# A change to a kernel

A Trainium2 kernel in raw Bass. Each change is traced through the code before it is run; then its result is given, and at the end why.

## The inputs

From the reference program:

~~~python
D_MODEL = 2048
BATCH = 1
SEQ = 256
DEPTH = 2
Q_BLOCK = 128
ROPE_THETA = 500000.0
ROPE_FRACTION_DENOM = 4
NORM_EPS = 1e-6
A_HEADS = 4
A_QK_DIM = 64
A_V_DIM = 128
B_HEADS = 4
B_HEAD_DIM = 128
IDX_HEADS = 8
IDX_DIM = 64
IDX_TOPK_MAX = 256
C_HEADS = 8
C_NOPE_DIM = 128
C_ROPE_DIM = 64
C_QK_DIM = C_NOPE_DIM + C_ROPE_DIM
C_V_DIM = 128
C_KV_RANK = 512
N_BRANCHES = 3
A_OUT = A_HEADS * A_V_DIM
B_OUT = B_HEADS * B_HEAD_DIM
C_OUT = C_HEADS * C_V_DIM
MIX_WIDTH = A_OUT + B_OUT + C_OUT
IN_WIDTHS = (
    A_HEADS * 2 * A_QK_DIM,
    A_HEADS * 2 * A_QK_DIM,
    A_OUT,
    B_HEADS * B_HEAD_DIM,
    B_HEAD_DIM,
    B_HEAD_DIM,
    IDX_HEADS * IDX_DIM,
    IDX_DIM,
    IDX_HEADS,
    C_HEADS * C_QK_DIM,
    C_KV_RANK,
    C_ROPE_DIM,
    N_BRANCHES * D_MODEL,
)
IN_WIDTH = sum(IN_WIDTHS)
D_FF = ((8 * D_MODEL + 3 * 256 - 1) // (3 * 256)) * 256
kernel_name = 'hybrid_gated_diff_dsa_mla_block'
_drawn_inputs = setup_inputs
def setup_inputs(seed: int = 0) -> dict:
    key = jax.random.key(seed)
    ks = jax.random.split(key, 20)
    def nrm(k, shape, scale):
        return jax.random.normal(k, shape, jnp.float32) * scale
    def gain(k, n):
        return 1.0 + 0.02 * jax.random.normal(k, (DEPTH, n), jnp.float32)
    return {
        'x': nrm(ks[0], (BATCH, SEQ, D_MODEL), 1.0),
        'attn_norm': gain(ks[1], D_MODEL),
        'w_in': nrm(ks[2], (DEPTH, D_MODEL, IN_WIDTH), D_MODEL ** -0.5),
        'a_q_norm': gain(ks[3], A_QK_DIM),
        'a_k_norm': gain(ks[4], A_QK_DIM),
        'a_lambda': nrm(ks[5], (DEPTH, 4, A_QK_DIM), 0.1),
        'a_sub_norm': gain(ks[6], A_V_DIM),
        'b_q_norm': gain(ks[7], B_HEAD_DIM),
        'b_k_norm': gain(ks[8], B_HEAD_DIM),
        'idx_k_norm': gain(ks[9], IDX_DIM),
        'c_q_norm': gain(ks[10], C_QK_DIM),
        'c_kv_norm': gain(ks[11], C_KV_RANK),
        'w_kv_b': nrm(ks[12], (DEPTH, C_KV_RANK, C_HEADS * (C_NOPE_DIM + C_V_DIM)), C_KV_RANK ** -0.5),
        'c_k_norm': gain(ks[13], C_QK_DIM),
        'w_branch': nrm(ks[14], (DEPTH, MIX_WIDTH, D_MODEL), MIX_WIDTH ** -0.5),
        'w_out': nrm(ks[15], (DEPTH, D_MODEL, D_MODEL), D_MODEL ** -0.5),
        'ffn_norm': gain(ks[16], D_MODEL),
        'w_gate_up': nrm(ks[17], (DEPTH, D_MODEL, 2 * D_FF), D_MODEL ** -0.5),
        'w_down': nrm(ks[18], (DEPTH, D_FF, D_MODEL), D_FF ** -0.5),
    }
def setup_inputs(seed=0):
    import zlib
    import numpy as np
    out = dict(_drawn_inputs(seed))
    spreads = {}
    factors = {'attn_norm': 3.419,
     'a_q_norm': 8.0,
     'a_k_norm': 8.0,
     'a_sub_norm': 7.711,
     'b_q_norm': 8.0,
     'b_k_norm': 8.0,
     'idx_k_norm': 6.831,
     'c_q_norm': 8.0,
     'c_kv_norm': 8.0,
     'c_k_norm': 8.0,
     'ffn_norm': 2.701}
    for name, (base, spread) in spreads.items():
        noise = np.random.default_rng([zlib.crc32(name.encode()), seed]).standard_normal(out[name].shape)
        drawn = base * np.exp(spread * noise) if base else spread * noise
        out[name] = __import__('jax').numpy.asarray(drawn.astype(out[name].dtype))
    for name, factor in factors.items():
        out[name] = (out[name] * factor).astype(out[name].dtype)
    return out
~~~

## The kernel

This version passes the check below. Parts that the changes do not touch are left out, as marked.

~~~python
import math
from contextlib import ExitStack, contextmanager
import numpy as np
import concourse.bass as bass
from concourse import mybir
from concourse.alu_op_type import AluOpType as ALU
F32 = mybir.dt.float32
F32R = mybir.dt.float32r
ACT = mybir.ActivationFunctionType
AX = mybir.AxisListType.X
ds = bass.ds
P = 128
SEQ, D, DEPTH = 256, 2048, 2
NT = SEQ // P
KT = D // P
A_HEADS, A_QK, A_V = 4, 64, 128
B_HEADS, B_DIM = 4, 128
I_HEADS, I_DIM = 8, 64
C_HEADS, C_NOPE, C_ROPE, C_V, C_RANK = 8, 128, 64, 128, 512
C_QK = C_NOPE + C_ROPE
# ... lines 21 to 24 left out
W_COLS = [2 * A_HEADS * A_QK, 2 * A_HEADS * A_QK, A_HEADS * A_V, B_HEADS * B_DIM, B_DIM, B_DIM,
          I_HEADS * I_DIM, I_DIM, I_HEADS, C_HEADS * C_QK, C_RANK, C_ROPE]
AQ, AK, AV, BQ, BK, BV, IQ, IK, IW, CQ, CKV, CKR, GATES = [sum(W_COLS[:n]) for n in range(len(W_COLS) + 1)]
N = 512
# ... lines 29 to 37 left out
B_KV = B_A + A_HEADS
B_C = B_KV + 1
B_BR = B_C + C_HEADS
# ... lines 41 to 44 left out
assert 0 < STUB <= N and C_HEADS + A_HEADS == NG and NF % 2 == 1
G_A, G_KV, G_C, ACT_GROUPS = B_A, B_A + A_HEADS, B_A + A_HEADS + NC, B_A + NG + NC
# ... lines 47 to 51 left out
MOVES = [(q, i) for q in range(4) for i in range(4)]
# ... lines 53 to 55 left out
ROT = {"a": A_QK // 4, "b": B_DIM // 4, "c": C_ROPE}
ROPE_AT = {"a": 0, "b": 2 * ROT["a"], "c": 2 * (ROT["a"] + ROT["b"])}
ROPE_W = 2 * sum(ROT.values())
GAINS = [("a_q_norm", A_QK), ("a_q_norm", A_QK), ("a_k_norm", A_QK), ("a_k_norm", A_QK), ("a_sub_norm", A_V),
         ("b_q_norm", B_DIM), ("b_k_norm", B_DIM), ("idx_k_norm", I_DIM), ("c_q_norm", C_QK), ("c_k_norm", C_QK)]
GA, _, _, _, GSUB, GBQ, GBK, GIK, GCQ, GCK, G_W = [sum(w for _, w in GAINS[:n]) for n in range(len(GAINS) + 1)]
# ... lines 62 to 70 left out
class Steps:
    def __init__(self, eng, sem, mark):
        self.eng, self.sem, self.mark, self.base, self.n = eng, sem, mark, 0, 0
    def hold(self):
        self.eng.sem_inc(self.mark, 1)
    def __call__(self, ins, wait=True):
        self.n += 1
        ins.then_inc(self.sem, 1)
        if wait:
            self.eng.wait_ge(self.sem, self.base + self.n)
    @contextmanager
    def turn(self, i, count, stride):
        base, n = self.base, self.n
        self.base, self.n = base + n + i * stride, 0
        yield
        assert 0 < self.n < stride, (self.n, stride)
        self.eng.sem_inc(self.sem, stride - self.n)
        self.base, self.n = base, n + count * stride
def hybrid_trunk(nc, x, attn_norm, w_in, a_q_norm, a_k_norm, a_lambda, a_sub_norm, b_q_norm, b_k_norm,
# ... lines 90 to 94 left out
    with ExitStack() as ctx:
        def sb(name, shape, dt=F32):
            return ctx.enter_context(nc.sbuf_tensor(name, shape, dt))
        def sem(name):
            return ctx.enter_context(nc.semaphore(name))
# ... lines 100 to 106 left out
        arena = sb("arena", [P, NT * (GATES + C_HEADS * (C_NOPE + C_V))])
        nat = sb("nat", [P, NT, N])
        tmp = sb("tmp", [P, 1024])
# ... lines 110 to 128 left out
        rsum = sb("rsum", [P, 2, NT])
        krot = sb("krot", [P, NT, C_ROPE])
        rck = sb("rck", [P, NT, C_HEADS])
        proj = arena[:, 0:NT * GATES].rearrange("p (t n) -> p t n", t=NT)
        kv = arena[:, NT * GATES:].rearrange("p (t h n) -> p t h n", t=NT, h=C_HEADS)
# ... lines 134 to 140 stand in the diff
            return small[:, a:a + n]
        qk_n = part(0, 512)
        iq_t, ik_t = part(1024, SEQ), part(1536, SEQ)
        bq_t = proj[:, :, BQ:BQ + 2 * SEQ]
        bq_turned = part(0, NT * N).rearrange("p (q k t s) -> p q k t s", q=4, k=4, t=NT)
        ik_rows = part(1792, NT * P).rearrange("p (t n) -> p t n", t=NT)
        rope_q = part(2048, 2 * NT * C_ROPE).rearrange("p (f t n) -> p f t n", f=2, t=NT)
        qr_all = proj[:, :, IQ:IQ + C_HEADS * C_ROPE]
        kr_all = proj[:, :, AK:AK + C_HEADS * C_ROPE]
        s_sb = part(2304, 2 * KEYS).rearrange("p (m n) -> p m n", m=2)
        c_nope = (part(0, 4 * SEQ).rearrange("p (a n) -> p a n", a=2), proj[:, :, AV:AV + 2 * SEQ])
        c_rope = ((part(1024, 2 * SEQ).rearrange("p (c n) -> p c n", c=2), part(1024, 4 * SEQ).rearrange("p (c n) -> p c n", c=2)),
# ... lines 153 to 159 stand in the diff
        turned, placed = part(2048, NT * N), part(1024, NT * N).rearrange("p (k s) -> p k s", k=4)
        ao_placed = arena[:, NT * GATES:NT * GATES + NT * N].rearrange("p (k s) -> p k s", k=4)
        spare = arena[:, NT * GATES:].rearrange("p (a n) -> p a n", n=NT * N)
        pre_turned, ak_turned = spare[:, 0], part(0, NT * N)
        ckv_placed, aq_t, ak_t = [spare[:, a].rearrange("p (k s) -> p k s", k=4) for a in (1, 2, 3)]
# ... lines 165 to 169 left out
        raw_landed = [sem(f"raw_landed{s}") for s in range(RING)]
        hi_ready, unit_done = sem("hi_ready"), sem("unit_done")
        lo_ready = sem("lo_ready")
        act_emptied, dve_emptied = sem("act_emptied"), sem("dve_emptied")
        attn_landed, const_landed, gains_landed = sem("attn_landed"), sem("const_landed"), sem("gains_landed")
        stored = [sem(f"stored{j}") for j in range(NC)]
        x_ready = [sem(f"x_ready{j}") for j in range(NC)]
        rope_landed = sem("rope_landed")
        half_t, half_hi, half_lo, gcol_out = sem("half_t"), sem("half_hi"), sem("half_lo"), sem("gcol_out")
        zeros_ready, top_rows, top_added = sem("zeros_ready"), sem("top_rows"), sem("top_added")
        pool_const, gcol_t, gains_free = sem("pool_const"), sem("gcol_t"), sem("gains_free")
        dve_step, dve_mark = sem("dve_step"), sem("dve_mark")
        var_ready, root_ready = sem("var_ready"), sem("root_ready")
        rx_ready, rs_ready = sem("rx_ready"), sem("rs_ready")
        gnow_ready = sem("gnow_ready")
        x_t, x_hi, x_lo = sem("x_t"), sem("x_hi"), sem("x_lo")
        m_rows, m_t, m_hi, m_lo = sem("m_rows"), sem("m_t"), sem("m_hi"), sem("m_lo")
        ckv_t, ckv_hi, ckv_lo = sem("ckv_t"), sem("ckv_hi"), sem("ckv_lo")
        ao_rows, ao_t, ao_hi, ao_lo = sem("ao_rows"), sem("ao_t"), sem("ao_hi"), sem("ao_lo")
        i_staged, i_t, i_sb, i_scored, i_relu, i_summed = (sem("i_staged"), sem("i_t"), sem("i_sb"),
                                                           sem("i_scored"), sem("i_relu"), sem("i_summed"))
        lam_dots, lam_exp = sem("lam_dots"), sem("lam_exp")
        head = {h: {n: sem(f"{h}_{n}") for n in ("staged", "qk_t", "qk_sb", "scored", "maxed", "exped", "p_ready",
                                                  "p_t", "p_sb", "o_done", "o_hi", "o_out")} for h in "abc"}
        gate_saved = sem("gate_saved")
        gate_back = [sem(f"gate_back{r}") for r in range(3)]
        gate_open = sem("gate_open")
        m_turned, m_placed = sem("m_turned"), sem("m_placed")
# ... lines 198 to 204 stand in the diff
        r_kv = rs[:, 72:74]
        block = ctx.enter_context(nc.Block())
        def units(l, blk):
            return l * (BLOCKS * UB) + blk * UB
        def lo_count(n, m):
            return n + (m + 1 + RING)
        def bank(pair, t=None, n=N):
            return acc[:, 2 * pair:2 * pair + 2, 0:n] if t is None else acc[:, 2 * pair + t, 0:n]
        @block.sync
        def _(sp):
# ... lines 215 to 226 left out
            def load_gain(l, i):
                at, (name, width) = sum(w for _, w in GAINS[:i]), GAINS[i]
                sp.dma_start(gains[:, at:at + width],
# ... lines 230 to 234 left out
            for l in range(DEPTH):
# ... lines 236 to 254 left out
                for c in range(0, A_HEADS):
# ... lines 256 to 260 left out
                for c in range(0, C_HEADS):
                    n = units(l, B_C) + c * UB
                    for m in range(UB):
                        unit(n, m, win, l, m, GATES + A_HEADS * N + c * N)
# ... lines 265 to 290 left out
        def _(pool):
# ... lines 292 to 301 left out
            def place(dst, blocks, moves=MOVES):
                dst = dst.rearrange("p k (t i s) -> p k t i s", t=NT, i=4)
                src = blocks.rearrange("p (k q t s) -> p k q t s", k=4, q=4, t=NT)
                for q, i in moves:
                    ins = pool.tensor_copy(dst[32 * q:32 * q + 32, :, :, i], src[32 * i:32 * i + 32, :, q])
                return ins
# ... lines 308 to 314 left out
            for l in range(DEPTH):
                pool.wait_ge(aq_rows, l + 1)
                place(aq_t, pre_turned).then_inc(a_placed, 1)
                pool.wait_ge(ckv_rows, l + 1)
                place(ckv_placed, pre_turned).then_inc(ckv_t, 1)
                pool.wait_ge(ak_rows, l + 1)
                place(ak_t, ak_turned).then_inc(a_placed, 1)
                for i in range(2):
                    probs_cols(head["a"], l * A_HEADS + i + 1, 0)
# ... lines 324 to 326 left out
                    for i in range(4):
                        ins = pool.tensor_copy(bq_cols[32 * q:32 * q + 32, :, :, i],
                                               bq_turned[32 * i:32 * i + 32, q].rearrange("p (a e) t s -> p a (e t) s", a=2))
                ins.then_inc(b_placed, 1)
# ... lines 331 to 360 stand in the diff
                    place(placed, turned, MOVES[:6] if j == NC - 1 else MOVES).then_inc(m_placed, 1)
                for j in range(NC):
                    pool.wait_ge(x_turned, l * NC + j + 1)
                    if j == 0:
# ... lines 365 to 367 left out
                    place(placed, turned, MOVES[:8] if j == NC - 1 else MOVES).then_inc(x_placed, 1)
                for j in range(NF):
                    pool.wait_ge(h_t, l * NF + j + 1)
                    place(hid_t[:, 4 * j:4 * j + 4], tmp[:, :]).then_inc(h_sb, 1)
        @block.tensor
        def _(pe):
            def unit(n, m, op, kt, pair, first, last, width=N):
                s = m % RING
                pe.wait_ge(hi_ready, n + (m + 1))
                for k in range(KU):
                    for t in range(NT):
                        for j in range(2):
                            pe.matmul(bank(pair, t, width), op[j][:, kt + k, t * P:(t + 1) * P], w_hi[:, s, k, 0:width],
                                      start=(first and k == 0 and j == 0), stop=False)
                pe.wait_ge(lo_ready, lo_count(n, m))
                for k in range(KU):
                    for t in range(NT):
                        mm = pe.matmul(bank(pair, t, width), op[0][:, kt + k, t * P:(t + 1) * P], w_lo[:, s, k, 0:width],
                                       start=False, stop=(last and k == KU - 1))
                mm.then_inc(unit_done, 1)
            def last_unit(n, m, op, kt, pair, width=N):
# ... lines 389 to 391 left out
                for t in range(NT):
                    for k in range(KU):
                        for j in range(2):
                            pe.matmul(bank(pair, t, width), op[j][:, kt + k, t * P:(t + 1) * P], w_hi[:, s, k, 0:width],
                                      start=False, stop=False)
                    for k in range(KU):
                        mm = pe.matmul(bank(pair, t, width), op[0][:, kt + k, t * P:(t + 1) * P], w_lo[:, s, k, 0:width],
                                       start=False, stop=(k == KU - 1))
                    mm.then_inc(unit_done if t else top_rows, 1)
            def whole(n, m0, op, pair, after, width=N, need=None):
                for m in range(UB):
                    if need:
                        need(m)
                    unit(n, m0 + m, op, KU * m, pair, m == 0, m == UB - 1, width)
                    if m in after:
                        after[m]()
            def rows_to_cols(b0, rows, tiles=4):
                for k in range(tiles):
                    for t in range(NT):
                        at = k * SEQ + t * P
                        mm = pe.transpose(acc[:, b0 + at // 512, at % 512:at % 512 + P],
# ... lines 413 to 442 left out
            def first_half(half):
                for k in (0, 1) if half == 0 else (2, 3):
                    for t in range(NT):
                        at = k * SEQ + t * P
                        mm = pe.transpose(acc[:, 4 + at // 512, at % 512:at % 512 + P], xs[:, t, k * P:(k + 1) * P], ident[:, :])
# ... lines 448 to 451 left out
            for l in range(DEPTH):
# ... lines 453 to 482 left out
                for i in range(PROJ2 // 2):
# ... lines 484 to 486 left out
                    for e in range(2):
                        pe.wait_ge(act_emptied, g + (e + 1))
                        def pair_t():
                            if h + e == l * PROJ2:
                                pe.wait_ge(i_staged, l + 1)
                                for t in range(NT):
                                    pe.transpose(acc[:, 4, SEQ + t * P:SEQ + (t + 1) * P], ik_rows[:, t], ident[:, :])
                                    pe.transpose(acc[:, 5, t * P:(t + 1) * P], proj[:, t, BK:BK + P], ident[:, :])
                            at = IQ + (i * 2 + e) * P
                            for t in range(NT):
                                mm = pe.transpose(acc[:, 4, t * P:(t + 1) * P], proj[:, t, at:at + P], ident[:, :])
# ... lines 498 to 506 left out
                A = head["a"]
                for i in range(A_HEADS // 2):
                    n = units(l, B_A + i * 2)
                    g = l * ACT_GROUPS + G_A + i * 2
                    h = l * A_HEADS + i * 2
                    for e in range(2):
                        pe.wait_ge(act_emptied, g + (e + 1))
                        def a_scores():
# ... lines 515 to 517 left out
                            for m in range(2):
                                r = slice(64 * m, 64 * m + 64)
                                scores(acc[:, 5 + m, 0:KEYS], [aq_t[r, i * 2 + e]], [ak_t[r, i * 2 + e]],
                                       A["scored"] if m else None)
                        def a_out(i):
                            pe.wait_ge(A["p_sb"], l * A_HEADS + i + 1)
                            pe.wait_ge(A["o_out"], l * A_HEADS + i + 1)
                            pt = p_t[:, 0]
                            v_rows = proj[:, :, AV + i * A_V:AV + (i + 1) * A_V]
# ... lines 527 to 532 left out
                for j in range(NC):
# ... lines 534 to 536 left out
                    if j == NC - 1:
                        pe.wait_ge(A["o_out"], (l + 1) * A_HEADS + 1)
                    for u in range(2):
                        unit(n, 2 * j + u, opb, KU * u, j % 2, u == 0, u == 1)
                        if (j, u) == (0, 1):
                            a_out(A_HEADS - 1)
                B, C = head["b"], head["c"]
                for i in range(C_HEADS // 2):
                    n = units(l, B_C + i * 2)
                    g = l * ACT_GROUPS + G_C + i * 2
                    h = l * C_HEADS + i * 2
                    hb = l * B_HEADS + i
                    for e in range(2):
# ... lines 550 to 556 stand in the diff
                                cq = CQ + hc * C_QK + C_ROPE
                                if e == 0:
                                    pe.transpose(acc[:, 5, t * P:(t + 1) * P], qr_all[:, t, i * P:(i + 1) * P], ident[:, :])
                                    pe.transpose(acc[:, 5, SEQ + t * P:SEQ + (t + 1) * P],
                                                 kr_all[:, t, i * P:(i + 1) * P], ident[:, :])
                                pe.transpose(acc[:, 4, t * P:(t + 1) * P], proj[:, t, cq:cq + C_NOPE], ident[:, :])
                                mm = pe.transpose(acc[:, 4, SEQ + t * P:SEQ + (t + 1) * P], kv[:, t, hc, 0:C_NOPE],
# ... lines 564 to 573 stand in the diff
                        def c_out(hc):
                            pe.wait_ge(C["p_sb"], l * C_HEADS + hc + 1)
                            pe.wait_ge(C["o_out"], l * C_HEADS + hc + 1)
                            out_t(4 if hc == C_HEADS - 1 else 7, kv[:, :, hc, C_NOPE:], p_t[:, 0], C["o_done"])
                        def b_scores():
                            pe.wait_ge(b_placed, l + 1)
                            pe.wait_ge(B["o_out"], hb + 1)
                            scores(acc[:, 5, 0:KEYS], [bq_t[:, i // 2, i % 2 * SEQ:(i % 2 + 1) * SEQ]], [bk_t[:, :]], B["scored"])
# ... lines 582 to 588 stand in the diff
                def branches(n, j, after):
                    for r, (pair, k0, us) in enumerate(((0, 4, (0, 1)), (3, 8, (2, 3, 4, 5)), (1, 0, (6, 7)))):
                        pe.wait_ge(dve_emptied, l * DVE_GROUPS + j * 3 + (r + 1))
                        if after is first_chunk:
                            if r == 0:
# ... lines 594 to 597 left out
                        for u in us:
                            if after is first_chunk and u < 2:
                                pe.wait_ge(B["o_out"], (l + 1) * B_HEADS + u)
                            if after is first_chunk and u in (2, 5):
                                pe.wait_ge(C["o_out"], (l + 1) * C_HEADS + (0 if u == 2 else 1))
                            unit(n, u, opb, k0 + KU * (u - us[0]), pair, u == us[0], u == us[-1])
                            if u in after:
                                after[u]()
                first_chunk = {1: lambda: c_out(C_HEADS - 1)}
# ... lines 607 to 654 left out
        def _(act):
# ... lines 656 to 697 left out
            for l in range(DEPTH):
# ... lines 699 to 732 left out
                def leave_proj(n, m, pair, col, width=N):
                    done(n, m)
                    act.wait_ge(rx_ready, l * 2 + 1)
                    for t in range(NT):
                        ins = copy(proj[:, t, ds(col, width)], bank(pair, t, width), rx[:, t:t + 1])
# ... lines 738 to 747 left out
                for i in range(PROJ2 // 2):
                    n, nq = bases(l, PROJ1 + i * 2)
                    h = l * PROJ2 + i * 2
                    for e in range(2):
# ... lines 752 to 761 left out
                        def leave(n):
                            leave_proj(n, e * UB + 7, e, (PROJ1 + PROJ2 - 1 - e - 2 * i) * N, N if i or e else STUB)
# ... lines 764 to 768 left out
                        through(n, nq, e * UB, {4: pair_sb, 6: pair_relu, 7: leave} |
# ... lines 770 to 788 left out
                A, B, C = head["a"], head["b"], head["c"]
                for i in range(A_HEADS // 2):
                    n, nq = bases(l, B_A + i * 2)
                    h = l * A_HEADS + i * 2
                    for e in range(2):
                        def a_o(i):
                            act.wait_ge(A["o_done"], l * A_HEADS + i + 1)
                            copy(proj[:, :, AQ + i * A_V:AQ + (i + 1) * A_V],
                                 acc[:, 7, 0:SEQ].rearrange("p (t n) -> p t n", t=NT)).then_inc(A["o_out"], 1)
                        def leave(n):
                            save_gate(n, e * UB + 7, e, l * ACT_GROUPS + i * 2 + (2 + G_A + e + 1),
                                      l * NG + i * 2 + e, l * (NG * 16) + i * 32 + (16 * e + 16))
                        through(n, nq, e * UB, {3: lambda n: exps(A, h + (e + 1), (0, 1)),
                                                7: leave} | ({1: lambda n: a_o(i * 2 + e - 1)} if i + e else {}))
# ... lines 803 to 807 left out
                through(n, nq, 0, {m: (lambda n, m=m: leave_kv(m)) for m in (1, 3, 5, 7)} |
                        {2: lambda n: a_o(A_HEADS - 1), 6: lambda n: root(l * ROOTS + 3, stats[:, 0:34], root_sb[:, 0:34])})
                def load_gate(r, piece, j):
                    act.dma_start(gates[:, ds(piece, 1)].rearrange("p k n -> p (k n)"),
                                  gate_store[ds(l * NG + BRANCH_ORDER[r] * NC + j, 1)].rearrange("a p n -> p (a n)"))\
                        .then_inc(gate_back[r], 16)
                for i in range(C_HEADS // 2):
                    n, nq = bases(l, B_C + i * 2)
                    h = l * C_HEADS + i * 2
# ... lines 817 to 823 stand in the diff
                                for m in range(2):
                                    r = slice(C_ROPE * m, C_ROPE * (m + 1))
                                    copy(c_rope[0][m][r, 1, 0:SEQ], acc[r, 5, 0:SEQ])
                                copy(c_rope[0][0][:, 0], acc[:, 5, SEQ:2 * SEQ])
                            copy(c_nope[0][:, :, e * SEQ:(e + 1) * SEQ], acc[:, 4, :].rearrange("p (a s) -> p a s", a=2))\
                                .then_inc(C["qk_sb"], 1)
                        def c_exps(n):
                            exps(C, h + (e + 1), (0,))
                        def b_exps(n):
                            exps(B, hb + 1, (1,))
                        def b_o(n):
                            act.wait_ge(B["o_done"], hb + 1)
                            copy(opb[0][:, ds(i + A_HEADS, 1), :].rearrange("p a s -> p (a s)"),
                                 acc[:, 5, 0:SEQ]).then_inc(B["o_hi"], 1)
                        def c_o(hc):
                            act.wait_ge(C["o_done"], l * C_HEADS + hc + 1)
                            copy(opb[0][:, A_HEADS + B_HEADS + hc], acc[:, 4 if hc == C_HEADS - 1 else 7, 0:SEQ])\
                                .then_inc(C["o_hi"], 1)
# ... lines 842 to 858 stand in the diff
                            after[3] = lambda n: root(l * ROOTS + 4, stats[:, 34:42], root_sb[:, 34:42])
                        through(n, nq, e * UB, after)
                def open_piece(r):
                    act.wait_ge(gate_back[r], l * (NC * 16) + 16)
                    g = gates[:, FIRST_PIECES[r]]
# ... lines 864 to 888 left out
                def all_saved(n):
                    c_o(C_HEADS - 1)
                    act.wait_ge(gate_saved, (l + 1) * (NG * 16) + 16)
                    open_piece(0)
                def ao_and_load(n):
                    act.wait_ge(ao_t, l + 1)
                    copy(opb[0][:, 0:4], ao_placed).then_inc(ao_hi, 1)
                    load_gate(0, 2, 1)
                def open_and_load_1(n):
                    open_piece(1)
                    load_gate(1, 3, 1)
                def open_and_load_2(n):
                    open_piece(2)
                    load_gate(2, 4, 1)
                n, nq = bases(l, B_BR)
                through(n, nq, 0, {1: all_saved, 2: ao_and_load, 4: open_and_load_1, 5: open_and_load_2})
                for j in range(1, NC - 1):
                    n, nq = bases(l, B_BR + j)
                    def open_and_load(n):
                        open_chunk(j)
                        load_gate(0, 4 * j + 2, j + 1)
                    through(n, nq, 0, {5: lambda n: merged_hi(j - 1), 2: open_and_load,
                                       4: lambda n: load_gate(1, 4 * j + 3, j + 1),
                                       6: lambda n: load_gate(2, 4 * j + 4, j + 1)})
# ... lines 913 to 961 left out
        def _(dve):
            step = Steps(dve, dve_step, dve_mark)
            def wait(s, v):
                dve.wait_ge(s, v)
# ... lines 966 to 971 left out
            def gain(at, d, h):
                return gains[:, at:at + d].unsqueeze(1).unsqueeze(1).to_broadcast([P, NT, h, d])
            def heads(ap, h):
                return ap.rearrange("p t (h d) -> p t h d", h=h)
            def turn(blocks, rows):
                return dve.transpose(blocks.rearrange("p (b t s) -> p t b s", b=N // 32, t=NT),
                                     rows.rearrange("p t (b s) -> p t b s", s=32))
            def squares(src, dst):
                h, d = src.shape[2], src.shape[3]
                v = tmp[:, 0:NT * h * d].rearrange("p (t h d) -> p t h d", t=NT, h=h)
                step(tt(v, src, src, ALU.mult))
                step(dve.tensor_reduce(dst, v, AX, ALU.add))
            def rope(X, h, rot, at):
                half = rot // 2
                ta = tmp[:, 0:NT * h * rot].rearrange("p (t h d) -> p t h d", t=NT, h=h)
                tb = tmp[:, 512:512 + NT * h * rot].rearrange("p (t h d) -> p t h d", t=NT, h=h)
                cc, ss = rope_sb[:, :, at:at + rot], rope_sb[:, :, at + rot:at + 2 * rot]
# ... lines 989 to 994 left out
            def reciprocal_roots(value, a, b, out, ready):
                v, r, y, z = stats[:, a:b], root_sb[:, a:b], tmp[:, 0:b - a], tmp[:, 64:64 + b - a]
# ... lines 997 to 1002 left out
            def chunk_squares(j):
                v = tmp[:, 0:NT * N].rearrange("p (t n) -> p t n", t=NT)
# ... lines 1005 to 1023 left out
            def softmax_in(S, value, b0, maps, scale, mask):
                m0, m1 = maps[0], maps[-1] + 1
                k = m1 - m0
                wait(S["scored"], value)
# ... lines 1028 to 1082 left out
            for l in range(DEPTH):
                A, B, C = head["a"], head["b"], head["c"]
# ... lines 1085 to 1131 left out
                def latent_tables():
                    half, at = C_ROPE // 2, ROPE_AT["c"]
# ... lines 1134 to 1136 left out
                    step(tt(rope_q[:, 0], cc, g(0, C_ROPE), ALU.mult), False)
                    step(tt(rope_q[:, 1, :, 0:half], ss[:, :, 0:half], g(half, half), ALU.mult), False)
                    step(tt(rope_q[:, 1, :, half:], ss[:, :, half:], g(0, half), ALU.mult), False)
                    nope = slice(GCK + C_ROPE, GCK + C_QK)
                    step(tt(gains[:, nope], gains[:, nope], gains[:, GCQ + C_ROPE:GCQ + C_QK], ALU.mult))
# ... lines 1142 to 1150 left out
                through(units(l, 2), 0, {0: [lambdas],
                                         1: [lambda: projected_squares(AK, proj[:, :, AQ:AK], 8, s_a[:, :, 0:8])]})
                through(units(l, 3), 0, {0: [latent_tables],
                                         1: [lambda: projected_squares(AV, proj[:, :, AK:AV], 8, s_a[:, :, 8:16])]})
                through(units(l, 4), 0, {})
                through(units(l, 5), 0, {
                    1: [lambda: projected_squares(BK, proj[:, :, BQ:BK], 4, stats[:, 34:42].rearrange("p (t h) -> p t h", t=NT)),
                        lambda: projected_squares(BV, proj[:, :, BK:BV], 1, stats[:, 42:44].rearrange("p (t h) -> p t h", t=NT))]})
                projected(PROJ1 - 1)
                squares(heads(proj[:, :, IK:IW], 1), stats[:, 32:34].rearrange("p (t h) -> p t h", t=NT))
# ... lines 1161 to 1169 left out
                def normed(X, h, d, r, g, rot, at):
                    step(tt(X, X, bc(r, d), ALU.mult))
                    step(tt(X, X, g, ALU.mult))
                    rope(X, h, rot, at)
                def index_rows():
                    normed(heads(proj[:, :, IK:IW], 1), 1, I_DIM, r_ik, gain(GIK, I_DIM, 1), ROT["a"], ROPE_AT["a"])
                    for m in range(2):
                        step(dve.tensor_copy(ik_rows[:, :, m * I_DIM:(m + 1) * I_DIM], proj[:, :, IK:IW]), False)
                    rope(heads(proj[:, :, IQ:IK], I_HEADS), I_HEADS, ROT["a"], ROPE_AT["a"])
                def index_weights():
                    step(dve.tensor_scalar(iws[:, :, :], proj[:, :, IW:IW + I_HEADS], I_HEADS ** -0.5 * I_DIM ** -0.5,
                                           None, ALU.mult), False)
                    step(dve.memset(score_i[:, :], 0.0))
                def norm_bk():
                    normed(heads(proj[:, :, BK:BV], 1), 1, B_DIM, r_bk, gain(GBK, B_DIM, 1), ROT["b"], ROPE_AT["b"])
                kr = krot[:, :, :].unsqueeze(2)
                def latent_squares():
                    projected(PROJ1 + 1)
                    squares(heads(proj[:, :, CKV:CKR], 1), stats[:, 24:26].rearrange("p (t h) -> p t h", t=NT))
                    squares(heads(proj[:, :, CKR:GATES], 1), stats[:, 42:44].rearrange("p (t h) -> p t h", t=NT))
                def shared_k():
                    projected(PROJ1)
                    step(tt(kr, heads(proj[:, :, CKR:GATES], 1), gain(GCK, C_ROPE, 1), ALU.mult))
                    rope(kr, 1, C_ROPE, ROPE_AT["c"])
                for i in range(PROJ2):
                    n = units(l, PROJ1 + i)
                    def norm_a():
                        a4 = heads(proj[:, :, ds(AQ + i * (4 * A_QK), 4 * A_QK)], 4)
                        g4 = gains[:, ds(GA + i * A_QK, A_QK)].unsqueeze(1).unsqueeze(1).to_broadcast([P, NT, 4, A_QK])
                        normed(a4, 4, A_QK, r_a[:, :, ds(i * 4, 4)], g4, ROT["a"], ROPE_AT["a"])
                    def norm_b():
                        b1 = heads(proj[:, :, ds(BQ + i * B_DIM, B_DIM)], 1)
# ... lines 1202 to 1213 left out
                    def turn_ckv():
                        wait(a_placed, l * 2 + 1)
                        turn(pre_turned, proj[:, :, CKV:CKR]).then_inc(ckv_rows, 1)
# ... lines 1217 to 1229 left out
                    if i == 1:
                        after[4] = [lambda: turn(pre_turned, proj[:, :, AQ:AK]).then_inc(aq_rows, 1)]
                    if i == PROJ2 - 1:
                        after[3].insert(0, lambda: turn(ak_turned, proj[:, :, AK:AV]).then_inc(ak_rows, 1))
# ... lines 1234 to 1244 left out
                def ao_squares(i):
                    wait(A["o_out"], l * A_HEADS + i + 2)
                    squares(heads(proj[:, :, AQ + i * A_V:AQ + (i + 1) * A_V], 1), s_ao[:, :, i:i + 1])
# ... lines 1248 to 1250 left out
                for i in range(A_HEADS):
                    h = l * A_HEADS + i
                    n = units(l, B_A + i)
                    def cq_squares():
                        at = CQ + i * (2 * C_QK)
                        squares(heads(proj[:, :, at:at + 2 * C_QK], 2), s_cq[:, :, i * 2:i * 2 + 2])
                    def q_rope():
                        half, at = C_ROPE // 2, CQ + i * (2 * C_QK)
                        X = heads(proj[:, :, at:at + 2 * C_QK], 2)
                        ta = tmp[:, 0:2 * P].rearrange("p (t h d) -> p t h d", t=NT, h=2)
                        tb = tmp[:, 512:512 + 2 * P].rearrange("p (t h d) -> p t h d", t=NT, h=2)
                        cc, ss = rope_q[:, 0], rope_q[:, 1]
                        step(tt(ta, X[:, :, :, 0:C_ROPE], over(cc, 2), ALU.mult), False)
                        step(tt(tb[:, :, :, 0:half], X[:, :, :, half:C_ROPE], over(ss[:, :, 0:half], 2), ALU.mult), False)
                        step(tt(tb[:, :, :, half:], X[:, :, :, 0:half], over(ss[:, :, half:], 2), ALU.mult))
                        step(tt(heads(qr_all[:, :, i * P:(i + 1) * P], 2), ta, tb, ALU.add))
                    def turn_bq():
                        wait(a_placed, l * 2 + 2)
                        for k in range(B_HEADS):
                            ins = dve.transpose(bq_turned[:, :, k].rearrange("p q t s -> p t q s"),
                                                proj[:, :, BQ + k * P:BQ + (k + 1) * P].rearrange("p t (q s) -> p t q s", s=32))
                        ins.then_inc(bq_rows, 1)
                    def q_zeros():
                        for m in range(2):
                            r = slice(C_ROPE * (1 - m), C_ROPE * (2 - m))
# ... lines 1276 to 1301 left out
                    rounds = TOPK // 8 // A_HEADS
# ... lines 1303 to 1308 left out
                    if i == A_HEADS - 1:
                        after[7].append(mask)
                    through(n, 0, after, UB, {3: [a_in], 4: [a_probs]})
                def means():
                    step(mean(0, 16, C_QK), False)
                    step(mean(16, 24, A_V), False)
                    step(mean(24, 26, C_RANK))
                    step(dve.reciprocal(stats[:, 44:46], stats[:, 24:26]))
                def k_squares(j):
                    wait(act_emptied, l * ACT_GROUPS + (2 + G_KV + j + 1))
                    squares(kv[:, :, 2 * j:2 * j + 2, 0:C_NOPE], s_ck[j // 2][:, :, j % 2 * 2:j % 2 * 2 + 2])
                def k_means(b):
# ... lines 1321 to 1323 left out
                    mean(26 + 8 * b, 34 + 8 * b, C_QK).then_inc(var_ready, 1)
                    wait(var_ready, l * ROOTS + 3 + b)
                def k_roots(b):
# ... lines 1327 to 1329 left out
                    if b == 0:
                        step(dve.tensor_scalar(rs[:, 48:64], rs[:, 48:64], C_QK ** -0.5, None, ALU.mult))
                    step(tt(heads(kr_all[:, :, b * 4 * C_ROPE:(b + 1) * 4 * C_ROPE], 4), over(krot[:, :, :], 4),
                            bc(r_ck[b], C_ROPE), ALU.mult))
                    step(tt(rck[:, :, 4 * b:4 * b + 4], r_ck[b], r_kv.unsqueeze(2).to_broadcast([P, NT, 4]), ALU.mult))
                def stage_k(hc):
                    for t in range(NT):
                        k, v = kv[:, t, hc, 0:C_NOPE], kv[:, t, hc, C_NOPE:]
# ... lines 1338 to 1346 stand in the diff
                                            6: [lambda: k_roots(0)], 7: [lambda: stage_k(0)]})
                for hc in range(C_HEADS):
                    i, e = hc // 2, hc % 2
                    h, hb = l * C_HEADS + hc, l * B_HEADS + i
                    def c_in():
                        wait(C["scored"], h + 1)
# ... lines 1353 to 1359 left out
                        ins.then_inc(C["maxed"], 1)
# ... lines 1361 to 1364 left out
                    def c_lo(hc):
                        out_lo(C, l * C_HEADS + hc + 1, 4 if hc == C_HEADS - 1 else 7, A_HEADS + B_HEADS + hc)
                    def ao_norm(i):
                        for t in range(NT):
                            o = proj[:, t, AQ + i * A_V:AQ + (i + 1) * A_V]
                            step(dve.scalar_tensor_tensor(o, o, r_ao[:, t, i:i + 1], gains[:, GSUB:GSUB + A_V],
                                                          ALU.mult, ALU.mult), t == 1)
                    def turn_head(blocks, rows):
                        return dve.transpose(blocks.rearrange("p q t s -> p t q s"),
                                             rows.rearrange("p t (q s) -> p t q s", s=32))
                    def turn_probs(S, value, m):
                        softmax_out(S, value, m)
# ... lines 1377 to 1389 stand in the diff
                        turn_head(cr_turned[:, :, 0], kr_all[:, :, at:at + P])
                        turn_head(cr_turned[:, :, 1], qr_all[:, :, at:at + P]).then_inc(cr_rows, 1)
                    before = {4: [c_in], 5: [lambda: turn_probs(C, h + 1, 0)]}
                    after = {m: [] for m in range(UB)}
                    if hc == 0:
                        after[0] += [lambda: k_squares(2)]
# ... lines 1396 to 1422 stand in the diff
                m_ = nat[:, :, :]
                def merge_part(j, n, e0, r, piece):
                    pair, last = ((0, 1), (3, 5), (1, 7))[r]
                    wait(unit_done, n + (RING + last + 1))
# ... lines 1427 to 1430 left out
                    tt(t_row if r else m_, bank(pair), gate, ALU.mult).then_inc(dve_emptied, 1)
# ... lines 1432 to 1440 left out
                def merged_turn(j):
                    wait(m_rows, l * NC + j + 1)
                    turn(turned, nat).then_inc(m_turned, 1)
                def ao_split():
                    wait(ao_hi, l + 1)
                    tt(opb[1][:, 0:4], ao_placed, opb[0][:, 0:4].bitcast(F32), ALU.subtract).then_inc(ao_lo, 1)
                e0 = l * DVE_GROUPS
                after = {m: [lambda r=r: merge_part(0, units(l, B_BR), e0, r, FIRST_PIECES[r])]
                         for r, m in enumerate((3, 6, 7))}
                after[2] = [lambda: c_lo(C_HEADS - 1)]
# ... lines 1451 to 1460 left out
                def x_chunk(j):
# ... lines 1462 to 1465 left out
                    turn(turned, xs[:, :, c]).then_inc(x_turned, 1)
# ... lines 1467 to 1488 left out
                def up_part(j, n):
# ... lines 1490 to 1498 left out
                    turn(tmp[:, :], nat).then_inc(h_t, 1)
# ... lines 1500 to 1507 left out
                with dve.Fori(1, NF - 1) as j, step.turn(j - 1, NF - 2, 16):
# ... lines 1509 to 1546 left out
~~~

## The check

Each version is built for the chip and then run in the instruction-level simulator with its race detector on. The run must end, and the outputs must be finite and agree with the reference within bounds. A version can fail by a data race, a semaphore race, a deadlock, NaN or inf, wrong values, a read of memory that it has not written, or a refusal by the build. The simulator fills memory that was never written with NaN and refuses most reads of bytes that still belong to an earlier tile.

## Change 1, to the kernel above

~~~diff
--- before.py
+++ after.py
@@ -134,7 +134,7 @@
         kv_rows = arena[:, NT * GATES:].rearrange("p (t n) -> p t n", t=NT)
         gates = arena[:, A_HEADS * A_V:A_HEADS * A_V + 13 * NT * N].rearrange("p (k n) -> p k n", n=NT * N)
         BRANCH_ORDER = (1, 2, 0)
-        FIRST_PIECES = (0, 1, 5)
+        FIRST_PIECES = (1, 0, 5)
         hid_t = arena[:, 0:4 * NF * SEQ].rearrange("p (k s) -> p k s", k=4 * NF)
         lamb = small[:, 3840:4096].rearrange("p (f d) -> p f d", f=4)
         def part(a, n):
@@ -153,7 +153,7 @@
                   (proj[:, 0, CKV:CKV + 2 * SEQ].rearrange("p (c n) -> p c n", c=2), proj[:, :, CKV:CKV + 2 * SEQ]))
         p_turned = [s_sb[:, m].rearrange("p (q j s) -> p q j s", q=4, j=3) for m in range(2)]
         def c_set(pair):
-            return 1 if pair == 2 else 0
+            return pair % 2
         c_turned = tmp[:, :].rearrange("p (q k t s) -> p q k t s", q=4, k=4, t=NT)
         cr_turned = kv[:, :, 0, :].rearrange("p c (q t s) -> p q c t s", q=4, t=NT)
         e_sb = part(3072, 2 * KEYS).rearrange("p (m n) -> p m n", m=2)
@@ -198,7 +198,7 @@
         x_turned, x_placed = sem("x_turned"), sem("x_placed")
         aq_rows, ak_rows, a_placed, ckv_rows = sem("aq_rows"), sem("ak_rows"), sem("a_placed"), sem("ckv_rows")
         bq_rows, b_placed = sem("bq_rows"), sem("b_placed")
-        c_rows, cr_rows, c_placed = sem("c_rows"), sem("cr_rows"), sem("c_placed")
+        c_rows, cr_rows, c_placed, c_moved = sem("c_rows"), sem("cr_rows"), sem("c_placed"), sem("c_moved")
         sig_ready, h_t, h_sb, jit_hi, jit_lo = (sem("sig_ready"), sem("h_t"), sem("h_sb"), sem("jit_hi"), sem("jit_lo"))
         r_cq = rs[:, 48:64].rearrange("p (t h) -> p t h", t=NT)
         r_ao = rs[:, 64:72].rearrange("p (t h) -> p t h", t=NT)
@@ -331,30 +331,31 @@
                 for i in range(2, A_HEADS):
                     probs_cols(head["a"], l * A_HEADS + i + 1, 0)
                 def pair_nope(pair):
-                    pool.wait_ge(c_rows, l * 2 + pair - 1)
+                    pool.wait_ge(c_rows, l * (C_HEADS // 2 - 1) + pair)
                     nope = c_nope[c_set(pair)].rearrange("p a (m i s) -> p a m i s", i=4, s=32)
                     for q in range(4):
                         for i in range(4):
-                            pool.tensor_copy(nope[32 * q:32 * q + 32, :, :, i],
-                                             c_turned[32 * i:32 * i + 32, q].rearrange("p (a e) t s -> p a (e t) s", a=2))
+                            ins = pool.tensor_copy(nope[32 * q:32 * q + 32, :, :, i],
+                                                   c_turned[32 * i:32 * i + 32, q].rearrange("p (a e) t s -> p a (e t) s", a=2))
+                    ins.then_inc(c_moved, 1)
                 def pair_rope(pair):
-                    pool.wait_ge(cr_rows, l * 2 + pair - 1)
+                    pool.wait_ge(cr_rows, l * (C_HEADS // 2 - 1) + pair)
                     for q in range(4):
                         rope_t = c_rope[c_set(pair)][q // 2][:, :, 0:SEQ].rearrange("p c (t i s) -> p c t i s", t=NT, i=4)
                         for i in range(4):
                             ins = pool.tensor_copy(rope_t[32 * q:32 * q + 32, :, :, i], cr_turned[32 * i:32 * i + 32, q])
                     ins.then_inc(c_placed, 1)
                 for hc in range(C_HEADS):
-                    if hc % 2 == 0 and hc in (2, 4):
-                        pair_nope(hc // 2 + 1)
-                    if hc == 6:
-                        pool.wait_ge(ao_rows, l + 1)
-                        place(ao_placed, tmp[:, :]).then_inc(ao_t, 1)
-                    if hc in (3, 5):
-                        pair_rope(hc // 2 + 1)
+                    if hc in (1, 3, 5):
+                        pair_nope((hc + 1) // 2)
                     if hc % 2 == 1:
                         probs_cols(head["b"], l * B_HEADS + hc // 2 + 1, 1)
                     probs_cols(head["c"], l * C_HEADS + hc + 1, 0)
+                    if hc in (1, 3, 5):
+                        pair_rope((hc + 1) // 2)
+                    if hc == 5:
+                        pool.wait_ge(ao_rows, l + 1)
+                        place(ao_placed, tmp[:, :]).then_inc(ao_t, 1)
                 for j in range(NC):
                     pool.wait_ge(m_turned, l * NC + j + 1)
                     pool.wait_ge(m_lo, l * NC + j + 1)
@@ -550,7 +551,7 @@
                         pe.wait_ge(act_emptied, g + (e + 1))
                         hc = i * 2 + e
                         def c_t():
-                            pe.wait_ge(C["staged"], l * 4 + hc + 1)
+                            pe.wait_ge(C["staged"], l * 2 + hc + 1)
                             if e == 0:
                                 pe.wait_ge(B["o_out"], hb + 1)
                             for t in range(NT):
@@ -564,10 +565,10 @@
                                                   ident[:, :])
                             mm.then_inc(C["qk_t"], 1)
                         def c_scores():
-                            if i < 2:
-                                pe.wait_ge(C["qk_sb"], l * 4 + hc + 1)
+                            if i == 0:
+                                pe.wait_ge(C["qk_sb"], l * 2 + hc + 1)
                             else:
-                                pe.wait_ge(c_placed, l * 2 + i - 1)
+                                pe.wait_ge(c_placed, l * (C_HEADS // 2 - 1) + i)
                             nope = c_nope[c_set(i)][:, :, e * SEQ:(e + 1) * SEQ]
                             rope_t = c_rope[c_set(i)][e][:, :, 0:SEQ]
                             scores(acc[:, 6, 0:KEYS], [nope[:, 0], rope_t[:, 1]], [nope[:, 1], rope_t[:, 0]], C["scored"])
@@ -582,7 +583,7 @@
                         def b_out():
                             pe.wait_ge(B["p_sb"], hb + 1)
                             out_t(5, proj[:, :, BV:BV + P], p_t[:, 1], B["o_done"])
-                        after = ({2: c_t} if i < 2 else {}) | {3: c_scores, 5 if e == 0 else 6: b_scores if e == 0 else b_out}
+                        after = ({2: c_t} if i == 0 else {}) | {3: c_scores, 5 if e == 0 else 6: b_scores if e == 0 else b_out}
                         if hc:
                             after[1] = lambda: c_out(hc - 1)
                         whole(n, e * UB, opa, e, after)
@@ -817,7 +818,7 @@
                     hb = l * B_HEADS + i
                     for e in range(2):
                         def c_qk_sb(n):
-                            act.wait_ge(C["qk_t"], l * 4 + i * 2 + e + 1)
+                            act.wait_ge(C["qk_t"], l * 2 + e + 1)
                             if i == 0 and e == 0:
                                 act.wait_ge(b_placed, l + 1)
                             if e == 0:
@@ -842,17 +843,17 @@
                         def leave(n):
                             save_gate(n, e * UB + 7, e, l * ACT_GROUPS + i * 2 + (2 + G_C + e + 1),
                                       l * NG + i * 2 + (A_HEADS + e), l * (NG * 16) + i * 32 + (16 * (A_HEADS + e) + 16))
-                        def first_gates(n):
-                            act.wait_ge(C["scored"], l * C_HEADS + C_HEADS - 2)
-                            act.wait_ge(cr_rows, l * 2 + 2)
-                            load_gate(0, FIRST_PIECES[0], 0)
-                            load_gate(2, FIRST_PIECES[2], 0)
                         def b_o_and_load(n):
                             b_o(n)
+                            load_gate(0, FIRST_PIECES[0], 0)
+                        def leave_and_load(n):
+                            leave(n)
+                            act.wait_ge(C["scored"], (l + 1) * C_HEADS)
                             load_gate(1, FIRST_PIECES[1], 0)
-                        after = ({2: c_qk_sb} if i < 2 else {}) | {4: c_exps, 6: b_exps if e == 0 else b_o, 7: leave}
-                        if i == C_HEADS // 2 - 1:
-                            after |= {6: b_o_and_load} if e else {5: first_gates}
+                            load_gate(2, FIRST_PIECES[2], 0)
+                        after = ({2: c_qk_sb} if i == 0 else {}) | {4: c_exps, 6: b_exps if e == 0 else b_o, 7: leave}
+                        if i * 2 + e == C_HEADS - 1:
+                            after |= {6: b_o_and_load, 7: leave_and_load}
                         if i + e:
                             after[1] = lambda n: c_o(i * 2 + e - 1)
                         if h + e == l * C_HEADS:
@@ -1338,9 +1339,9 @@
                         step(dve.tensor_scalar(v, v, r_kv[:, t:t + 1], None, ALU.mult), False)
                         ins = dve.scalar_tensor_tensor(k, k, rck[:, t, hc:hc + 1], gains[:, GCK + C_ROPE:GCK + C_QK],
                                                        ALU.mult, ALU.mult)
-                        if t == 0 or hc > 3:
+                        if t == 0 or hc > 1:
                             step(ins, t == 1)
-                    if hc < 4:
+                    if hc < 2:
                         ins.then_inc(C["staged"], 1)
                 through(units(l, B_KV), 0, {3: [lambda: ao_squares(A_HEADS - 1), lambda: k_squares(0)], 4: [means],
                                             5: [lambda: k_squares(1), lambda: k_means(0)],
@@ -1377,13 +1378,16 @@
                         wait(S["p_ready"], value)
                         dve.transpose(p_turned[m].rearrange("p q j s -> p j q s"),
                                       e_sb[:, m].rearrange("p (j q s) -> p j q s", j=3, q=4)).then_inc(S["p_t"], 1)
+                    def turn_ao():
+                        wait(c_moved, (l + 1) * (C_HEADS // 2 - 1))
+                        turn(tmp[:, :], proj[:, :, 0:A_HEADS * A_V]).then_inc(ao_rows, 1)
                     def turn_q():
                         for m in range(2):
-                            at = CQ + (hc + 3 + m) * C_QK + C_ROPE
+                            at = CQ + (hc + 2 + m) * C_QK + C_ROPE
                             turn_head(c_turned[:, :, m], proj[:, :, at:at + C_NOPE])
                     def turn_k():
                         for m in range(2):
-                            ins = turn_head(c_turned[:, :, 2 + m], kv[:, :, hc + 3 + m, 0:C_NOPE])
+                            ins = turn_head(c_turned[:, :, 2 + m], kv[:, :, hc + 2 + m, 0:C_NOPE])
                         ins.then_inc(c_rows, 1)
                     def turn_rope():
                         at = (i + 1) * P
@@ -1396,27 +1400,27 @@
                         after[1] += [lambda: k_squares(3), lambda: k_means(1)]
                         after[2] += [lambda: stage_k(1)]
                         after[3] += [lambda: k_roots(1)]
-                        after[6] += [lambda: stage_k(2)]
-                        after[7] += [lambda: stage_k(3)]
+                        after[4] += [lambda: stage_k(2)]
+                        after[6] += [lambda: stage_k(3)]
                     else:
                         after[2] += [lambda: c_lo(hc - 1)]
                     if e == 0:
                         before[6] = [lambda: softmax_in(B, hb + 1, 5, (1,), B_DIM ** -0.5, score_i[:, :])]
                         if hc in (2, 4):
-                            after[7] += [turn_rope]
+                            after[0] += [lambda: stage_k(hc + 2)]
+                            after[1] += [lambda: stage_k(hc + 3)]
+                        if hc < C_HEADS - 2:
+                            after[6] += [turn_q]
+                            after[7] += [turn_k]
                     else:
                         after[1] += [lambda: turn_probs(B, hb + 1, 1)]
-                        if hc in (1, 3):
-                            after[2] += [lambda: stage_k(hc + 3)]
-                            after[3] += [lambda: stage_k(hc + 4)]
-                            after[6] += [turn_q]
+                        if hc < C_HEADS - 1:
+                            after[2] += [turn_rope]
                         after[7] += [lambda: out_lo(B, hb + 1, 5, A_HEADS + i)]
-                        if hc in (1, 3):
-                            after[7] += [turn_k]
                     if 2 <= hc <= 5:
                         after[3] += [lambda: ao_norm(hc - 2)]
                     if hc == 5:
-                        after[7] += [lambda: turn(tmp[:, :], proj[:, :, 0:A_HEADS * A_V]).then_inc(ao_rows, 1)]
+                        after[7] += [turn_ao]
                     if hc == C_HEADS - 1:
                         after[7] += [lambda: dve.sem_inc(gains_free, 1)]
                     through(units(l, B_C + hc), 0, after, UB, before)
~~~

### Trace

1. The diff, hunk by hunk.
- `FIRST_PIECES` becomes (1, 0, 5): arena columns for the first gates of branch order r = 0, 1, 2.
- `c_set(pair)` becomes `pair % 2`: sets 0,1,0,1 instead of 0,0,1,0.
- New semaphore `c_moved`.
- Pool: `pair_nope`/`pair_rope` run for pairs 1, 2, 3 at hc = 1, 3, 5; `pair_rope` moves behind the probability copies; the `ao_placed` copy moves to the end of hc = 5.
- PE: `c_t` only for i = 0, counts `l * 2`; other pairs wait `c_placed` with 3 per layer.
- ACT: `c_qk_sb` only for i = 0; first gate loads move to hc = 7, m = 6 and 7.
- DVE: `stage_k` signals `staged` only for heads 0, 1; `turn_ao`; turns read `hc + 2 + m`; new schedule for `stage_k`, `turn_q`, `turn_k`, `turn_rope`.

2. Counts. `turn_k` runs at hc = 0, 2, 4 and `turn_rope` at 1, 3, 5, so `c_rows` and `cr_rows` gain 3 per layer. Pool waits `l * 3 + pair`: 1, 2, 3, then 4, 5, 6. `c_placed` and `c_moved` also gain 3. PE waits `l * 3 + i` for i = 1..3. `staged`, `qk_t` and `qk_sb` gain 2 per layer; the waits are `l*2+hc+1` and, on ACT, `l*2+e+1` with i = 0. All agree.

3. Indices. At hc = 0 the turns read heads 2, 3; at 2, heads 4, 5; at 4, heads 6, 7. `turn_rope` uses `(i + 1) * P`, so i = 0, 1, 2 gives pairs 1, 2, 3. The pool's (hc+1)//2 gives 1, 2, 3.

4. Is K staged before it is turned? Heads 2 and 3 are staged at hc = 0 after units 4 and 6; `after[6]` lists `stage_k(3)` first and `turn_q` second, with `turn_k` in `after[7]`. For hc > 1 both halves pass through `step`, the t = 1 one waiting, so the same-engine read-after-write that the Trainium skill's VectorE page warns of is closed. Heads 4, 5 are staged at hc = 2 units 0, 1, and heads 6, 7 at hc = 4. Their roots come from `k_roots(1)` at hc = 0 unit 3, earlier. `shared` rope products for heads 4-7 also come from it, before `turn_rope` at hc = 3.

5. Can `tmp` be overwritten under the pool? `c_turned` is all of `tmp`. The `k_squares` and `k_roots(1)` calls stand at hc = 0 units 0 to 3, before `turn_q` at unit 6. The next `turn_q` is hc = 2 unit 6. DVE has by then passed `wait(C["scored"], h + 1)` for head 2, whose scores waited `c_placed >= 1`, which follows `pair_nope(1)` on the pool queue. The same holds at hc = 4 through `c_placed >= 2`. The last overwrite, `turn_ao`, could precede such a chain, but it waits `c_moved >= 3`. The softmax helpers' bodies are partly left out; no printed line between shows them touching `tmp`.

6. Does `cr_turned` destroy live data? It is `kv[:, :, 0, :]`, head 0's K and V. The first write is hc = 1 after unit 2. K of head 0 was transposed at hc = 0. V is read by `c_out(0)` at hc = 1 unit 1. `after[2]` begins with `c_lo(0)`, whose `out_lo` produces the residue of that output; its own wait line is left out, but the residue needs the finished output. Then `turn_rope` follows. Rewrites at hc = 3 and 5 follow `c_placed` 1 and 2 through heads 2 and 4.

7. Operand sets. Set 1 nope is `proj` columns 1024..1535 of both rows, the old A values. `a_out(3)` reads 1408..1535 during the KV block; `pair_nope(1)` waits `c_rows`, after DVE saw head 0 scored, which PE issues later than `a_out(3)`. Set 0 is rewritten for pair 2 after `c_rows >= 2`, issued at hc = 2 unit 7, after head 2 was scored and so after heads 0 and 1. Set 1 for pair 3 waits on hc = 4's turn, after head 4 was scored. `pair_rope` follows in pool order. The zero halves are not written by either copy, so they persist; the body of `q_zeros`, in the A block, is partly left out.

8. Gate pieces. GATES is 5000. Piece 1 is arena 1536..2559: row 0 of `bq_t`, BK, BV and 256 columns of `qr_all`. It loads after `b_o` with i = 3 has waited the last `B["o_done"]`, behind the last B scores and values. The `qr_all` columns there belong to pairs 0 and 1, consumed long before. Piece 0 is 512..1535, row 0 of `kr_all` and of set 1 nope. Piece 5 is 5632..6655, row 1 columns 632..1655: `kr_all`, set 1 nope and the first 120 columns of `bq_t`. Pair 3 now reads set 1 until head 7 is scored, and both loads follow `act.wait_ge(C["scored"], (l + 1) * C_HEADS)`. The removed `cr_rows` wait is covered: the last turn leads to `c_placed` 3, then to the scores. Normalised A output in columns 0..511 (row 1: 5000..5511) is untouched.

9. Are the gates stored before they are loaded? The loads read groups 4, 8 and 0. The save at hc = 6 carries count 176, that is ten stores with the offset of 16 which `all_saved` shows, so groups 0..9 are in DRAM. The body of `save_gate` is left out.

10. Cycles? Pool at hc = 5 needs `c_rows` 3 (DVE hc = 4), the B and C probabilities (DVE hc = 5 units 1 and 5), `cr_rows` 3 (DVE hc = 5 unit 2), then `ao_rows` (DVE hc = 5 unit 7). DVE's `turn_ao` needs only `c_moved` 3, incremented first in the pool's hc = 5 trip, and `out_lo` of B needs the pool's B copy, also earlier. PE head 6 needs `c_placed` 3, before the pool's `ao_rows` wait. No loop.

11. Pool neighbours. `ao_placed` covers arena 10000..11023, including row 0 of `cr_turned`, which `pair_rope(3)` reads just before. The Trainium skill's GPSIMD page says consecutive Pool instructions are no barrier between cores. Formerly B's copy stood behind `pair_rope(3)` and its semaphore reached DVE before `ao_rows`; now no semaphore links the last `pair_rope` to `ao_rows`. The page's stated hazard is a read after another core's write, and this is a write after a read. The pool also stalls on `ao_rows`, issued about five units after `cr_rows`. This stays a residual doubt. Values of heads 0..3 under `ao_placed` are finished: `c_out(3)` runs at hc = 4.

12. PSUM. Banks 4 and 5 lose the transposes for pair 1. `b_scores` still waits `B["o_out"]`; bank 6 reuse follows `c_out(hc - 1)`, which waits the previous probabilities.

13. Forecast: counts, operands and lifetimes close. The riskiest new access is the load of pieces 0 and 5 over set 1 and `kr_all`, closed by the wait for all eight `C["scored"]`; the pool's write over `cr_turned` is the remaining uncertainty. A pass is expected.

Verdict before the run: it passes the check (chance of passing: 79 in 100).

### Result

The version failed with a data race.

~~~text
RaceCondition: Single-core race (core 0)
WRITE(arena) without proper synchronization with prior op READ(arena) which is Pool instruction #363, but this WRITE is only synchronized with Pool instructions through #346.
Prior Instruction I-2532 :  PL TensorCopy wait:S[cr_rows]>=3 out=[dt.float32@arena_set+4424:[[14096, 32], [128, 4], [1, 32]]] in=[dt.float32@arena_set+10000:[[14096, 32], [2048, 2], [1, 64]]] 
Current Instruction I-2549 :  PL TensorCopy wait:S[ao_rows]>=1 out=[dt.float32@arena_set+10000:[[14096, 32], [128, 8], [1, 32]]] in=[dt.float32@tmp_set:[[1024, 32], [256, 4], [1, 64]]] 
~~~

## Trying a fix

Step 11 already found this. #363 (I-2532) is the `q = i = 0` copy of `pair_rope(3)`, reading arena 10000; I-2549 is a `place(ao_placed, ...)` copy writing there. `ao_rows` covers only #346. A Pool wait on the last rope copy's `c_placed` closes exactly that gap.

~~~diff
--- before.py
+++ after.py
@@ -355,4 +355,5 @@
                         pair_rope((hc + 1) // 2)
                     if hc == 5:
+                        pool.wait_ge(c_placed, (l + 1) * (C_HEADS // 2 - 1))
                         pool.wait_ge(ao_rows, l + 1)
                         place(ao_placed, tmp[:, :]).then_inc(ao_t, 1)
~~~

`c_placed` gains three per layer, so 3 and then 6 are reached only by the last copy of `pair_rope(3)`, which already stands earlier in the Pool queue. Every read of `cr_turned` then precedes the write, and no cycle arises. The PE waits on `c_placed` keep their counts. The remaining risk is a second race that this one hid, around the early gate loads or the left-out helper bodies. Chance of passing: 84 in 100.

The patched version passed the check.

The run confirms that the report is gone and that no second fault shows in the check; the patched version was not run on a chip. The patch cures the fault for the check and keeps every line of the change. It gives up one overlap: the first `ao_placed` copy can no longer start while `pair_rope(3)` is finishing. The try's "covers only #346" should read: covers the Pool instructions through #346. The hunks of the change were not tested alone.

## Why change 1 failed

The message supplies the rule: Pool program order does not count for this checker, and an earlier conflicting Pool instruction must be reached through a semaphore wait or an explicit drain. `c_moved` reaches only as far as `pair_nope(3)`, which stands ahead of `pair_rope(3)`. Before the change `pair_rope` stood ahead of the B probability copies, so their chain back through `out_lo` to `ao_rows` likely covered it; that helper's body is left out.

A chip should not be harmed (not run). All these copies span 32 partitions starting at multiples of 32. With cores counted from the operand's start, one core handles the lower 16 and another the upper 16, in reads and writes alike. By the Trainium skill's GPSIMD page, a core starts the next instruction after its own share of the last. Thus the repair satisfies the checker.

On a chip. Only the checker objects to this; by the code and the pages no harm to the result on a chip follows (not run).

The trace in hindsight. Step 11 went wrong in its conclusion. It found the overlap and the missing semaphore, then set them aside as "a residual doubt", because the hazard on the GPSIMD page is a read after another core's write, and because about five units separate `cr_rows` from `ao_rows`. Neither closes an access pair for a race detector: elapsed time is not an order, and a write after a read conflicts too.

The printed code decided it: `ins.then_inc(c_placed, 1)` is the only increment attached to those copies, PE waits for it before the head 6 scores, and of Pool's pair copies `turn_ao` waits only for those through the last one that `c_moved` counts. Step 10 named both semaphores to rule out a cycle but did not ask which Pool instructions each one ordered before `ao_rows`. Step 13 then ranked the gate loads as the riskiest access, although the pool write had no closing line. The counts in step 2, the columns in step 8 and the count of 176 in step 9 hold on recount.

To carry over. When a block of Pool copies is moved past another, find each later Pool access that conflicts with the block: a write over bytes that it reads or writes, or a read of bytes that it writes. For each, find an explicit Pool drain between the two, or the semaphore chain that starts with an increment on the last conflicting copy or on a later Pool copy. This checker does not accept Pool program order or elapsed time as that chain.
